# A change to a kernel

A Trainium2 kernel in raw Bass. Each change is traced through the code before it is run; then its result is given, and at the end why.

## The inputs

From the reference program:

~~~python
D_MODEL = 2048
BATCH = 1
SEQ = 512
DEPTH = 2
HEAD_DIM = 64
MIX_WIDTH = D_MODEL // 4
BRANCH_W = MIX_WIDTH // 2
N_HEADS = BRANCH_W // HEAD_DIM
N_IN_PARTS = 8
ROPE_THETA = 10000.0
DIL_PAIRS = ((128, 1), (512, 4), (2048, 16))
DIL_STEPS = 128
MOBA_BLOCK = 256
MOBA_TOPK = 3
DIFF_HEAD_DIM = HEAD_DIM // 2
Q_BLOCK = 128
RMS_EPS = 1e-6
N_ODD = DEPTH // 2
DEPTH_2 = 1
D_MIX = D_MODEL
D_A = D_MIX // 4
D_B = D_MIX // 4
D_C = D_MIX // 4
D_D = D_MIX // 4
GDN_HEAD_DIM = 128
GDN_HEADS = D_A // GDN_HEAD_DIM
GDN_CONV = 4
GDN_CHUNK = 64
GDN_CHUNK_LOG2 = 6
LRU_BLOCKS = 8
LRU_BLOCK_DIM = D_B // LRU_BLOCKS
LRU_CONV = 4
LRU_C = 8.0
SGU_GROUPS = 4
SGU_GROUP_DIM = D_C // SGU_GROUPS
SGU_CHUNK = 128
SCONV_WIDTH = 3
D_FF = (D_MODEL * 11) // 4
FFN_CONV = 3
IN_SIZES = (D_A, D_A, D_A, D_A, GDN_HEADS, GDN_HEADS, D_B, D_B, 2 * D_C, D_D, D_D, D_D)
N_IN = 4 * D_A + 2 * GDN_HEADS + 2 * D_B + 2 * D_C + 3 * D_D
EPS = 1e-6
_drawn_inputs = setup_inputs
def setup_inputs(seed=0):
    out = dict(first_inputs(seed))
    for name, value in second_inputs(seed + 1).items():
        if name != "x":
            out[name + "_2"] = value
    return out
def setup_inputs(seed=0):
    import zlib
    import numpy as np
    out = dict(_drawn_inputs(seed))
    spreads = {}
    factors = {'diff_lam': 3.224,
     'diff_subln_g': 6.403,
     'lru_ba_2': 64.0,
     'lru_bx_2': 33.249,
     'sgu_ln_b_2': 22.615,
     'ffn_conv_b_2': 6.853,
     'lru_conv_b_2': 3.219}
    for name, (base, spread) in spreads.items():
        noise = np.random.default_rng([zlib.crc32(name.encode()), seed]).standard_normal(out[name].shape)
        drawn = base * np.exp(spread * noise) if base else spread * noise
        out[name] = __import__('jax').numpy.asarray(drawn.astype(out[name].dtype))
    for name, factor in factors.items():
        out[name] = (out[name] * factor).astype(out[name].dtype)
    return out
~~~

## The kernel

This version passes the check below. Parts that the changes do not touch are left out, as marked.

~~~python
from contextlib import ExitStack
import numpy as np
import concourse.bass as bass
from concourse import mybir
F32 = mybir.dt.float32
F32R = mybir.dt.float32r
ALU = mybir.AluOpType
ACT = mybir.ActivationFunctionType
AX = mybir.AxisListType.X
P128 = 128
D = 2048
S = 512
KT = D // P128
# ... lines 14 to 18 left out
PAD = 4
D_FF = (D * 11) // 4
SEGS = D_FF // 512
FFT = D_FF // P128
# ... lines 23 to 27 left out
M2_QUADS = dict(lru=2, sgu=2, sc=3, qkvz=4)
# ... lines 29 to 35 left out
G_L = [0, 8]
# ... lines 37 to 45 left out
               ("ffn_conv", 6 * FFT), ("ffn_b", 2 * FFT)]
PARAM = {}
_n = 0
for _name, _size in PARAM_SIZES:
    PARAM[_name] = _n
# ... lines 51 to 57 stand in the diff
CONST = {}
_n = 0
for _name, _size in CONST_SIZES:
    CONST[_name] = _n
    _n += _size
N_CONST = _n
def shape_constants():
    c = np.zeros((P128, N_CONST), np.float32)
    def put(name, a):
        c[:, CONST[name]:CONST[name] + a.shape[1]] = a
    p, f = np.arange(128)[:, None], np.arange(128)[None, :]
    same = (p // 64) == (f // 64)
    put("ident", (p == f).astype(np.float32))
    put("ones", np.ones((128, 128), np.float32))
    put("eps", np.full((128, 1), EPS, np.float32))
    put("one", np.ones((128, 1), np.float32))
    put("halves", (p // 64 == np.arange(2)[None, :]).astype(np.float32))
# ... lines 75 to 91 stand in the diff
    dist = np.concatenate([128 * b + p - f for b in (3, 2, 1, 0)], axis=1)
    put("causal", np.where(dist >= 0, 0.0, NEG).astype(np.float32))
    n = ((dist >= 0) & (dist <= 128)).astype(int) + ((dist >= 0) & (dist % 4 == 0)) + ((dist >= 0) & (dist % 16 == 0))
    put("dilated", np.where(n > 0, np.log(np.maximum(n, 1)) * HEAD ** 0.5, NEG).astype(np.float32))
    put("chunk_tri", (same & (p <= f)).astype(np.float32))
    put("chunk_all", same.astype(np.float32))
    put("half_a", np.broadcast_to(p < 64, (128, 128)).astype(np.float32))
    put("half_b", np.broadcast_to(p >= 64, (128, 128)).astype(np.float32))
    q, g = p % 64, np.arange(64)[None, :]
    put("gdn_masks", np.concatenate([np.where(g >= q, 0.0, NEG), g > q, g == q, 0 * g + 0 * q], axis=1).astype(np.float32))
    put("tri01", (f >= p).astype(np.float32))
# ... lines 103 to 105 left out
        self.eng, self.sem, self.n, self.loop = eng, sem, 0, None
# ... lines 107 to 121 left out
class Beats:
    def __init__(self):
        self.now, self.streams = 0, ()
    def along(self, *streams):
        self.streams = streams
    def until(self, n):
        while self.now < n:
            yield
# ... lines 130 to 137 left out
def two_blocks_kernel(nc, weights, x_in, params, consts, w_ba, alog_dt, lam_rows, sgu_rows, sgu_wsT,
                      lru_wa, lru_wx, out):
    ctx = ExitStack()
    with ctx:
        sems = {}
        def sem(name):
# ... lines 144 to 150 stand in the diff
            return sem(name), n + (IN_LAYER_0[name] if l else 0)
        class Region:
            def __init__(self, at, end):
                self.at, self.end = at, end
            def take(self, name, shape, dt=F32):
                size = int(np.prod(shape[1:])) * 4
                at = self.at
                self.at = (at + size + 31) // 32 * 32
                assert self.at <= self.end, (name, self.at, self.end)
                return nc.alloc_sbuf_tensor_at(name, shape, dt, offset=at)
        BASE, END = 16512, 229344
# ... lines 162 to 170 left out
        squares = top.take("squares", [128, 2, S])
# ... lines 172 to 174 left out
        X0 = top.at
# ... lines 176 to 183 left out
        wl = Region(W0, END)
        proj = wl.take("proj", [128, 16, PAD + S])
        proj_r = nc.alloc_sbuf_tensor_at("proj_r", [128, 16, PAD + S], F32R, offset=W0)
        y_split = [nc.alloc_sbuf_tensor_at(f"y_split{n}", [128, 4, S], F32R, offset=W0 + n * (8 * 4 * (PAD + S) + 128))
# ... lines 188 to 194 stand in the diff
        v_tok = wl.take("v_tok", [128, 4, 256])
        qk_hi0 = wl.take("qk_hi0", [128, S], F32R)
# ... lines 197 to 208 stand in the diff
        row_max, neg_max, den, rden = (small[:, 32 * k:32 * k + 32] for k in range(4))
        lam_sb = small[:, 128:256]
        lam_s = small[:, 256:264]
        lam_prod = small[:, 264:296]
        subln_c = small[:, 296:297]
        Y = nc.alloc_sbuf_tensor_at("Y", [128, 16, S], F32, offset=X0)
# ... lines 215 to 226 left out
        k_be = nc.alloc_sbuf_tensor_at("k_be", [128, 4, S], F32, offset=proj_end)
        w_t = nc.alloc_sbuf_tensor_at("w_t", [128, 4, S], F32, offset=proj_end)
        n_pow = nc.alloc_sbuf_tensor_at("n_pow", [128, 2, S], F32, offset=proj_end + 16 * S)
        nt_pow = nc.alloc_sbuf_tensor_at("nt_pow", [128, 2, S], F32, offset=proj_end + 24 * S)
        N_STATES = 4
        state = nc.alloc_sbuf_tensor_at("state", [128, N_STATES, S], F32, offset=proj_end + 16 * S)
        state_g = nc.alloc_sbuf_tensor_at("state_g", [128, S], F32, offset=ROOT_AT)
        v_new = nc.alloc_sbuf_tensor_at("v_new", [128, 3, 256], F32, offset=proj_end + 32 * S)
        decay = nc.alloc_sbuf_tensor_at("decay", [128, 2, S], F32, offset=(W0 + 12 * (PAD + S) * 4 + 31) // 32 * 32)
        attn_t = nc.alloc_sbuf_tensor_at("attn_t", [128, 2, S], F32, offset=SQUARES_AT)
        gdn_o = nc.alloc_sbuf_tensor_at("gdn_o", [128, 4, S], F32, offset=H0)
        attn_z = nc.alloc_sbuf_tensor_at("attn_z", [128, 4, S], F32, offset=H0 + 4 * KT * S)
        gs0 = nc.alloc_sbuf_tensor_at("gdn_small", [128, 1024], F32, offset=X0)
        gdn_c = nc.alloc_sbuf_tensor_at("gdn_c", [128, 6, 128], F32, offset=X0 + 4096)
        ba_raw = gs0[:, 0:128]
        ba_tok = gs0[:, 128:160]
        beta, gate, g_tmp, exp_g, be, kgs = (gs0[:, 160 + 16 * k:176 + 16 * k] for k in range(6))
# ... lines 244 to 249 left out
        ba_hi = nc.alloc_sbuf_tensor_at("ba_hi", [128, 128], F32R, offset=X0 + 8192 - 1024)
        ba_lo = nc.alloc_sbuf_tensor_at("ba_lo", [128, 128], F32R, offset=X0 + 8192 - 512)
        y2 = nc.alloc_sbuf_tensor_at("y2", [128, 16, S], F32, offset=W0)
        y_acc = nc.alloc_sbuf_tensor_at("y_acc", [128, 16, S], F32, offset=X0)
# ... lines 254 to 261 left out
        w_hi_ahead = nc.alloc_sbuf_tensor_at("w_hi_ahead", [128, UNIT], F32R, offset=W0 + 16 * S * 4)
        w_lo_ahead = nc.alloc_sbuf_tensor_at("w_lo_ahead", [128, UNIT], F32R, offset=W0 + 16 * S * 4 + 4 * UNIT)
        x_back = nc.alloc_sbuf_tensor_at("x_back", [128, 16, S], F32, offset=H0)
        w_hi_end = nc.alloc_sbuf_tensor_at("w_hi_end", [128, 2, UNIT], F32R, offset=H0 + 4 * KT * S)
        w_lo_end = nc.alloc_sbuf_tensor_at("w_lo_end", [128, 2, UNIT], F32R, offset=H0 + 4 * KT * S + 8 * UNIT)
# ... lines 267 to 270 left out
        ps = ctx.enter_context(nc.psum_tensor("ps", [128, 8, 512], F32))
        SS = 7
        rstd_g = squares[:, 0, :]
        ba_rows = squares[0:8, 1, :]
        lru_xc, lru_r, lru_i, lru_a = Y[:, 8:12, :], Y[:, 12:16, :], Y[:, 0:4, :], Y[:, 4:8, :]
        PARTS = (0, 1, 2, 4, 5, 6, 3, 7)
        def weight_unit(n):
            for u0 in U_L:
                if u0 <= n < u0 + U_IN:
                    i = n - u0
                    place, half = (i % 2, i // 2) if i < 4 else (i // 2, i % 2)
                    part = PARTS[place]
                    return u0 + (2 * half + part if part < 2 else 2 * part + half)
            return n
        ROPED = ((0, 1, 2, 3, 8, 9, 10, 11), (0, 1, 2, 3))
        S_STEPS = (((3, 0),), ((2, 0), (0, 384)), ((1, 0),))
        Z_AT = (0, 512, 1024, 1280)
        Z_STEPS = (((0, 0),), ((1, 0), (3, 384)), ((2, 0),))
        def z_of(h):
            return probs[:, 2 * (h % 2) + h // 2, :]
# ... lines 291 to 297 stand in the diff
        NORM_AT, SQRT_AT, DIFF_AT = (74, 108), (75, 109), (79, 111)
        GATE_AT = ((114, 128), (118, 128))
        Y_AT = ((116, 118, 128, 128), (124, 125, 128, 128))
        HI_AT = ((32, 40, 48, 58, 64, 73, 80, 88, 96, 105, 112, 120), (32, 40, 48, 56, 64, 72, 80, 88, 96, 104, 114, 120))
        LO_AT = ((33, 45, 52, 60, 67, 75, 82, 92, 99, 106, 114, 121), (33, 45, 52, 59, 68, 77, 81, 92, 99, 105, 118, 121))
# ... lines 303 to 337 left out
        bank_free = sem("bank_free")
# ... lines 339 to 359 left out
        def _(sp):
# ... lines 361 to 364 left out
            for n in range(2, U_M2):
                sp.wait_ge(w_ready, n + 1)
                sp.dma_start(raw[:, n % 2, :], weights[weight_unit(n)]).then_inc(raw_landed[n % 2], 16)
                for l in range(2):
                    if n in (U_L[l] + 18, U_L[l] + 19):
                        first = 2 * (n - U_L[l] - 18)
                        sp.wait_ge(w_used, U_L[l] + U_IN + 1)
                        if l == 1:
                            sp.wait_ge(sem("x_spilled"), 64)
# ... lines 374 to 390 left out
            for n, t in enumerate(POOL_TILES):
                sp.wait_ge(sem("out_pool"), n + 1)
                sp.dma_start(out[:, t, H2], y_acc[:, t, H2]).then_inc(sem("out_stored"), 16)
            for n, t in enumerate(END_TILES):
# ... lines 395 to 398 left out
        def _(pool):
            order = Order(pool, pool_order)
            def add_squares(stage, tiles, cols=slice(0, S)):
                for t in tiles:
                    if t == 0:
                        continue
                    n = 16 * stage + t
                    pool.wait_ge(sq_ready, n + 1)
                    if t == 1:
                        nc.gpsimd.tensor_tensor(root[:, cols], squares[:, 0, cols], squares[:, 1, cols], ALU.add).then_inc(sq_used, 2)
# ... lines 409 to 426 stand in the diff
                        pool.dma_start(x1[:, 4 * k:4 * k + 4, :], X[:, 4 * k:4 * k + 4, :]).then_inc(sem("x_spilled"), 16)
            pool.wait_ge(x_ready, 2 * 16)
            order.link(pool.memset(proj[:, :, 0:PAD], 0.0))
            order.link(pool.memset(gate_a[:, :, :], 0.0))
            pool.memset(gate_x[:, :, :], 0.0).then_inc(sem("pads_ready"), 1)
            pool.wait_ge(sem("pads_ready"), 1)
            for dst, src in ((gate_a, lru_wa), (gate_x, lru_wx)):
                for b in range(2):
                    pool.dma_start(dst[64 * b:64 * b + 64, :, 64 * b:64 * b + 64],
# ... lines 436 to 441 left out
            for k in range(4):
                pool.dma_start(x_spill[:, 4 * k:4 * k + 4, :], X[:, 4 * k:4 * k + 4, :]).then_inc(sem("x_spilled"), 16)
            pool.wait_ge(sem("mixer_out"), 1)
            for k, name in enumerate(("chunk_tri", "chunk_all", "half_a", "half_b")):
# ... lines 446 to 456 left out
            pool.wait_ge(sem("x_spilled"), 128)
# ... lines 458 to 463 left out
            for k in range(4):
                pool.dma_start(x_spill2[:, 4 * k:4 * k + 4, :], X[:, 4 * k:4 * k + 4, :]).then_inc(sem("x_spilled"), 16)
            pool.wait_ge(sem("x_spilled"), 192)
# ... lines 467 to 476 left out
            for n, t in enumerate(POOL_TILES):
                pool.wait_ge(sem("tile_scaled"), 52 + t + 1)
                nc.gpsimd.tensor_tensor(y_acc[:, t, H2], y_acc[:, t, H2], x_back[:, t, H2], ALU.add).then_inc(sem("out_pool"), 1)
        @block.tensor
        def _(pe):
# ... lines 482 to 488 left out
            def project_unit(u0, g0, i, s, h0, opening=False, beat=None, between=None, spare=None):
# ... lines 490 to 496 left out
                for k in range(8):
# ... lines 498 to 504 left out
                        mm = pe.matmul(o, w_lo[:, s % 2, w], h_hi[:, t, :], start=False, stop=(t == 15))
                    if k == 7:
                        mm.then_inc(w_used, 1)
                    if beat is not None:
# ... lines 509 to 527 stand in the diff
                    if part == 0:
                        pe.wait_ge(bank_free, G_L[l] + (3, 6)[br] + 2)
                        if br == 0:
                            pe.wait_ge(root_ready, l + 1)
                        elif l == 0:
                            pe.wait_ge(*since("o_read", l, 2))
                        else:
                            pe.wait_ge(*since("o_read", l, 2))
                    else:
                        pe.wait_ge(*since("v_tok_ready", l, 2 * br + 1))
                    for tt in (2 * part, 2 * part + 1):
                        for c in range(2):
                            at = 256 * (tt % 2) + 128 * c
                            mm = turn(ps[:, 7, at:at + 128], proj[:, 8 * br + 4 + c, PAD + 128 * tt:PAD + 128 * tt + 128])
                    mm.then_inc(sem("v_turned"), 1)
            def scores(l, n, beat):
                tile, at_hi = q_tile(l, n)
                q_parts = (qk_hi[at_hi][:, :], proj_r[:, tile, PAD:])
                k_parts = (qk_hi[at_hi + 2][:, :], proj_r[:, tile + 2, PAD:])
                for st, blocks in enumerate(S_STEPS):
# ... lines 548 to 555 stand in the diff
                        for kind, (a, b) in enumerate(((0, 0), (0, 1), (1, 0))):
                            for m in range(2):
                                rows = qk_rows(l, n, m)
                                mm = pe.matmul(ps[:, 4 + m, at:at + 128 * (i + 1)], q_parts[a][rows, 128 * i:128 * i + 128],
                                               k_parts[b][rows, 0:128 * (i + 1)], start=(kind == 0), stop=(kind == 2))
                                if kind == 2 and (i, at) == blocks[-1]:
                                    mm.then_inc(sem("sc_done"), 1)
            def turn_probs(l, h, buf, at, beat):
                for f, blocks in enumerate((((0, 0), (0, 1), (0, 2), (0, 3)), ((1, 1), (1, 2), (1, 3), (3, 3)), ((2, 2), (2, 3)))):
# ... lines 565 to 569 left out
                    for c, (kt, i) in enumerate(blocks):
                        mm = turn(ps[:, 6, 128 * c:128 * c + 128], probs[:, buf, Q_OFF[i] + 128 * kt:Q_OFF[i] + 128 * kt + 128])
                    mm.then_inc(sem("turned"), 1)
# ... lines 573 to 599 left out
            def norm_sums(k, beat):
                yield from beat.until(NORM_AT[k])
                pe.wait_ge(sem("oc_sq"), k + 1)
                if k == 1:
                    pe.wait_ge(*since("o_read", 1, 3))
                pe.matmul(ps[:, 7, :], attn_c[:, 0, :], squares[:, 0, :], start=True, stop=True).then_inc(sem("oc_sums"), 1)
            def stick_scores(j, st):
                blocks = Z_STEPS[st]
                if (j, st) == (0, 0):
                    pe.wait_ge(bank_free, G_L[1] + 5 + 2)
                    pe.wait_ge(*since("sc_read", 1, 24))
# ... lines 611 to 624 left out
            def stick_suffix(h):
# ... lines 626 to 630 left out
                for kt in range(4):
                    at = Z_AT[kt]
                    n = 512 - 128 * kt
                    for k2 in range(kt, 4):
                        o = at % 512 + 128 * (k2 - kt)
                        for part in range(2):
                            mm = pe.matmul(ps[:, 4 + at // 512, o:at % 512 + n], sums_r[:, 0 if k2 == kt else 1, :],
                                           sp_split[:, part, Z_OFF[k2]:Z_OFF[k2] + 512 - 128 * k2],
                                           start=(k2 == kt and part == 0), stop=(k2 == 3 and part == 1))
# ... lines 640 to 663 left out
            def project_out(l, beat):
                pe.wait_ge(w_ready, U_L[l] + U_IN + 3)
                for j in range(4):
                    pe.wait_ge(bank_free, G_L[l] + (7 if j < 2 else 8) + 2)
# ... lines 668 to 683 left out
                        if j < 3:
                            mm.then_inc(sem("out_tile"), 1)
                        else:
                            mm.then_inc(w_used, 1)
# ... lines 688 to 697 stand in the diff
                    project_unit(U_L[l], G_L[l], s // 4, s % 4, 16 * l, opening=(s < 4), beat=beat)
                    if s == 2:
                        sum_squares(l)
                project_out(l, beat)
# ... lines 702 to 798 left out
            def delta_rule(beat):
# ... lines 800 to 860 left out
                for i, (b0, use) in enumerate(((6, C_Q), (4, F_Q))):
# ... lines 862 to 871 left out
                for i, (b0, use) in enumerate(((6, C_W), (4, F_W))):
# ... lines 873 to 884 left out
                for i, (b0, use) in enumerate(((6, C_U), (4, F_U))):
# ... lines 886 to 907 left out
            beat.along(delta_rule(beat))
# ... lines 909 to 1042 left out
            def project_y_last():
                pe.wait_ge(w_ready, U_WO2 + 12 + 3 + 3)
                for half, cols in enumerate((H1, H2)):
# ... lines 1046 to 1057 left out
            def sum_y(half, cols):
# ... lines 1059 to 1061 left out
                for j in range(2):
# ... lines 1063 to 1066 left out
                    mm = pe.matmul(o, ones, squares[:, j, cols], start=False, stop=(j == 1))
# ... lines 1068 to 1144 left out
            def sum_half(half, cols):
# ... lines 1146 to 1150 left out
                pe.matmul(ps[:, half, H1], ones, squares[:, 1, cols], start=False, stop=True).then_inc(sem("sq_summed"), 1)
# ... lines 1152 to 1173 left out
        def _(act):
# ... lines 1175 to 1181 left out
            def square(n, t_ap):
                if n >= 2:
                    act.wait_ge(sq_used, n - 1)
                A(squares[:, n % 2, :], t_ap, ACT.Square).then_inc(sq_ready, 1)
# ... lines 1186 to 1221 left out
            def round_qk(l, beat):
                for n, t in enumerate(ROPED[l]):
                    yield from beat.until(ROPE_AT[n] + 3)
                    if n == 2:
                        act.wait_ge(h_ready, 16 * l + 16)
                        if l == 1:
                            act.wait_ge(sem("x_spilled"), 64)
                    if n == 3:
                        act.wait_ge(rstd_ready, l + 1)
                    if n == 4:
                        act.wait_ge(*since("sc_done", l, 12))
                    act.wait_ge(*since("roped", l, n + 1))
                    A(qk_hi[n % 4][:, :], proj[:, t, PAD:], ACT.Copy).then_inc(sem("qk_hi_ready"), 1)
            def take_values(l, br, beat):
                for part in range(2):
                    yield from beat.until(V_AT[l][br] + 2 * part + 1)
                    act.wait_ge(*since("v_turned", l, 2 * br + part + 1))
# ... lines 1239 to 1249 left out
            def take_pt(l, h, pt, at, free, beat):
                for f, (a, n) in ((0, (0, 512)), (2, (1024, 256))):
# ... lines 1252 to 1254 left out
                    act.wait_ge(*since("turned", l, 3 * h + f + 1))
# ... lines 1256 to 1263 left out
            def diff_values(n, beat):
# ... lines 1265 to 1277 left out
                A(squares[:, 0, :], o, ACT.Square).then_inc(sem("oc_sq"), 1)
                yield from beat.until(SQRT_AT[k])
                act.wait_ge(sem("oc_sums"), k + 1)
                A(squares[:, 0, :], ps[:, 7, :], ACT.Sqrt, bias=eps_c, scale=1.0 / HEAD).then_inc(sem("oc_root"), 1)
            def silus(l, br, beat):
                yield from beat.until(GATE_AT[l][br])
                t = 8 * br + 6
                if br == 0:
                    act.wait_ge(bank_free, G_L[l] + 7 + 2)
                    A(proj[:, t:t + 2, PAD:], proj[:, t:t + 2, PAD:], ACT.Silu).then_inc(sem("gates"), 1)
                else:
                    for j in range(2):
                        if j == 0:
                            act.wait_ge(sem("gate_tiles"), l + 1)
                        else:
                            act.wait_ge(bank_free, G_L[l] + 8 + 2)
# ... lines 1294 to 1303 left out
            def lam_exps(beat):
# ... lines 1305 to 1308 left out
                act.wait_ge(*since("roped", 1, 4))
# ... lines 1310 to 1351 left out
            for l in range(2):
# ... lines 1353 to 1359 left out
                if l == 0:
                    beat.along(round_qk(l, beat), take_values(l, 0, beat), take_values(l, 1, beat),
                               *(pair_values(n, beat) for n in range(4)), *(exps(l, n, beat) for n in range(4)),
                               silus(l, 0, beat), silus(l, 1, beat), *(round_y(l, k, beat) for k in range(4)))
                else:
                    beat.along(lam_exps(beat), round_qk(l, beat), take_values(l, 0, beat),
# ... lines 1366 to 1489 left out
            def take_w_and_u():
                for i, (b0, use) in enumerate(((6, C_W), (4, F_W))):
# ... lines 1492 to 1494 left out
                for i, (b0, use) in enumerate(((6, C_U), (4, F_U))):
# ... lines 1496 to 1594 left out
            def square_half(half, j):
                cols = (H1, H2)[half]
                act.wait_ge(sq_used, 77 + j)
                A(squares[:, j, cols], ps[:, 2 + 2 * half + j, cols], ACT.Square).then_inc(sq_ready if half else sem("sq_half"), 1)
# ... lines 1599 to 1676 left out
            for half, cols in enumerate((H1, H2)):
                for t in range(16):
# ... lines 1679 to 1685 left out
                    A(squares[:, n % 2, cols], y_acc[:, t, cols], ACT.Square).then_inc(sq_ready, 1)
# ... lines 1687 to 1690 left out
        def _(dve):
# ... lines 1692 to 1718 left out
                low_part(t, t, par("g0", t))
                if t in (7, 11):
                    step_lo(0, t // 4 - 1)
            def rope(l, beat):
# ... lines 1723 to 1737 stand in the diff
                    dve.wait_ge(*since("qk_hi_ready", l, n + 1))
                    V.tensor_tensor(proj_r[:, t, PAD:], proj[:, t, PAD:], qk_hi[n % 4][:, :].bitcast(F32),
                                    ALU.subtract).then_inc(sem("qk_split"), 1)
            def mask_scores(l, n, beat):
                mask, scale = (n // 2, HEAD ** -0.5) if l == 0 else (1, 32 ** -0.5)
                for st, blocks in enumerate(S_STEPS):
                    yield from beat.until(PAIR_AT[l][n] + 2 * st + 1)
                    if st == 0 and n == 0:
                        dve.wait_ge(sem("attn_c_landed"), 16 * 7)
                        dve.wait_ge(sq_ready, 16 * l + 16)
                        if l == 1:
                            dve.wait_ge(sem("x_spilled"), 64)
                    if st == 0 and n >= 2:
                        dve.wait_ge(*since("turned", l, (6, 3)[l] * (n - 1)))
                    for m in range(2):
                        h = 2 * n + m
                        dve.wait_ge(*since("sc_done", l, 6 * n + 2 * st + m + 1))
                        for i, at in blocks:
                            ins = V.tensor_tensor_reduce(
                                out=probs[:, h % 4, Q_OFF[i]:Q_OFF[i] + 128 * (i + 1)], in0=ps[:, 4 + m, at:at + 128 * (i + 1)],
                                in1=mask_sb[:, mask, 128 * (3 - i):512], scale=scale, scalar=-3.0e38, op0=ALU.add,
                                op1=ALU.max, accum_out=row_max[:, 4 * h + i:4 * h + i + 1])
                        ins.then_inc(sem("sc_read"), 1)
                dve.wait_ge(*since("sc_read", l, 6 * n + 6))
                V.tensor_scalar(neg_max[:, 8 * n:8 * n + 8], row_max[:, 8 * n:8 * n + 8], -1.0, None,
                                ALU.mult).then_inc(sem("neg_max"), 1)
            def take_pt(l, h, pt, at, free, beat):
# ... lines 1765 to 1767 left out
                dve.wait_ge(*since("turned", l, 3 * h + 2))
# ... lines 1769 to 1779 left out
            def combine(n, beat):
# ... lines 1781 to 1792 left out
                for i in range(4):
                    b = slice(Q_OFF[i], Q_OFF[i] + 128 * (i + 1))
                    ins = V.scalar_tensor_tensor(out=probs[:, (0, 2, 0, 3)[n], b], in0=probs[:, b0 + 1, b],
                                                 scalar=rden[:, 8 * n + 4 + i:8 * n + 5 + i],
                                                 in1=probs[:, b0, b], op0=ALU.mult, op1=ALU.add)
                ins.then_inc(sem("normed"), 1)
                yield from take_pt(1, n, n % 2, PAIR_AT[1][n] + 12, n // 2, beat)
            def lam_value(beat):
                lambda_init = 0.8 - 0.6 * float(np.exp(-0.3))
                yield from beat.until(32)
                dve.wait_ge(sem("attn_c_landed"), 16 * 7)
                for k in range(2):
                    V.tensor_tensor_reduce(out=lam_prod, in0=lam_sb[:, 64 * k:64 * k + 32],
                                           in1=lam_sb[:, 64 * k + 32:64 * k + 64], scale=1.0, scalar=0.0,
                                           op0=ALU.mult, op1=ALU.add, accum_out=lam_s[:, k:k + 1])\
# ... lines 1808 to 1813 left out
                order.link(V.tensor_scalar(lam_s[:, 5:6], lam_s[:, 4:5], -lambda_init, None, ALU.add))
            def norm_diff(k, beat):
# ... lines 1816 to 1819 left out
                order.link(V.reciprocal(squares[:, 0, :], squares[:, 0, :]))
                V.scalar_tensor_tensor(out=o, in0=o, scalar=subln_c, in1=squares[:, 0, :], op0=ALU.mult,
# ... lines 1822 to 1836 left out
            def stick_z(j, st):
                if j == 1 and st == 0:
                    dve.wait_ge(sem("sp_split"), 2)
                for m in range(2):
                    if (j, st) == (0, 0):
                        dve.wait_ge(*(since("normed", 1, 4) if m else since("turned", 1, 9)))
# ... lines 1843 to 1847 left out
            def stick_abs(h):
                z = z_of(h)
                dve.wait_ge(sem("z_read"), 8 * (h // 2) + 7 + h % 2)
                if h < 2:
                    dve.wait_ge(*since("turned", 1, 12))
# ... lines 1853 to 1856 left out
            def stick_sp(h):
# ... lines 1858 to 1860 left out
                order.link(V.scalar_tensor_tensor(out=L, in0=z, scalar=0.0, in1=L, op0=ALU.max, op1=ALU.add))
# ... lines 1862 to 1869 left out
            def stick_log(h):
# ... lines 1871 to 1879 left out
                for kt in range(4):
                    b = z[:, Z_OFF[kt]:Z_OFF[kt] + 128]
                    ins = V.tensor_tensor(b, b, attn_c[:, 3, :], ALU.add)
# ... lines 1883 to 1903 left out
            for l in range(2):
                def take(place):
                    dve.wait_ge(w_used, U_L[l] + 2 * place + 1 + 2)
                    for j in range(2):
                        ins = V.tensor_tensor(proj[:, 2 * PARTS[place] + j, PAD:PAD + S], ps[:, 2 * (place % 2) + j, :],
                                              rstd[:, :], ALU.mult)
                        if place == 7 and j == 0:
                            ins.then_inc(sem("gate_tiles"), 1)
                    ins.then_inc(bank_free, 1)
# ... lines 1913 to 1922 left out
                if l == 0:
                    beat.along(rope(l, beat), low_qk(l, beat), *(normalise(n, m, beat) for n in range(4) for m in range(2)),
                               *(mask_scores(l, n, beat) for n in range(4)), *(finish_y(l, k, beat) for k in range(4)))
                else:
                    beat.along(lam_value(beat), rope(l, beat), low_qk(l, beat), *(combine(n, beat) for n in range(4)),
# ... lines 1928 to 1941 left out
                for q in range(4):
                    if q:
                        step_lo(U_L[l] + U_IN, q)
                    for j in range(4):
# ... lines 1946 to 1951 left out
                        V.tensor_tensor(X[:, t, :], x_res[:, t, :], ps[:, OUT_BANKS[j], :], ALU.add).then_inc(x_ready, 1)
# ... lines 1953 to 1964 left out
            def conv(outs, ins, taps, pad, last, bias=None):
                n = len(taps[0])
                for k in range(n):
                    for r, (o, x) in enumerate(zip(outs, ins)):
                        xk = x[:, pad - n + 1 + k:pad - n + 1 + k + S]
                        if k == 0:
                            ins_ = V.tensor_scalar(o, xk, taps[r][0], bias[r] if bias else None, ALU.mult,
                                                   ALU.add if bias else ALU.bypass)
                        else:
                            ins_ = V.scalar_tensor_tensor(out=o, in0=xk, scalar=taps[r][k], in1=o, op0=ALU.mult, op1=ALU.add)
# ... lines 1975 to 1979 left out
            def group_add(k, sq):
                for t in range(1, 4):
                    dve.wait_ge(sem("group_sq"), 4 * k + t + 1)
                    ins = V.tensor_tensor(sq[:, 0, :], sq[:, 0, :], sq[:, t, :], ALU.add)
# ... lines 1984 to 2023 left out
            order.link(V.tensor_tensor(lru_s[:, 16:20], lru_s[:, 12:16], lru_s[:, 4:8], ALU.add))
# ... lines 2025 to 2030 left out
            def lru_conv(taps):
                for k in taps:
                    for t in range(4):
                        o, x, w = lru_xc[:, t, :], proj[:, t, PAD - 3 + k:PAD - 3 + k + S], par("lru_conv", 4 * t + k)
                        if k == 0:
                            ins = V.tensor_scalar(o, x, w, par("lru_b", t), ALU.mult, ALU.add)
                        else:
                            ins = V.scalar_tensor_tensor(out=o, in0=x, scalar=w, in1=o, op0=ALU.mult, op1=ALU.add)
# ... lines 2039 to 2042 left out
            for n in range(2):
                for s in range(4):
                    step(U_SGU + 4 * n, s, 8 + 4 * n)
                    if (n, s) == (0, 0):
                        dve.wait_ge(bank_free, G_SGU + 2)
                        dve.wait_ge(sem("x_spilled"), 128)
# ... lines 2049 to 2051 left out
                    if (n, s) == (1, 1):
                        dve.wait_ge(sem("lru_a"), 4)
                        dve.wait_ge(sem("lru_tanh"), 4)
                        for half in range(2):
                            a, r = lru_a[:, 2 * half:2 * half + 2, :], lru_r[:, 2 * half:2 * half + 2, :]
                            order.link(V.tensor_tensor(lru_a2[:, :, :], a, a, ALU.mult))
                            ins = V.scalar_tensor_tensor(out=r, in0=lru_a2[:, :, :], scalar=1.0, in1=r, op0=ALU.add, op1=ALU.mult)
# ... lines 2059 to 2064 left out
                    if (n, s) == (1, 3):
# ... lines 2066 to 2068 left out
                        for t in range(4):
                            ins = V.tensor_tensor_scan(lru_xc[:, t, :], lru_a[:, t, :], lru_i[:, t, :], 0.0,
                                                       ALU.mult, ALU.add)
# ... lines 2072 to 2075 left out
            for n in range(3):
                for s in range(4):
# ... lines 2078 to 2093 left out
                    if (n, s) == (1, 2):
# ... lines 2095 to 2101 left out
                        V.tensor_tensor(Y[:, 12:16, :], Y[:, 12:16, :], bm(sgu_sb[:, 1, :], 4), ALU.add)\
# ... lines 2103 to 2106 left out
                    if (n, s) == (2, 1):
                        for g in range(4):
                            dve.wait_ge(sem("sgu_mixed"), g + 1)
                            ins = V.tensor_tensor(Y[:, 8 + g, :].rearrange("p (n t) -> p n t", t=128),
                                                  ps[:, 4 + g, :].rearrange("p (n t) -> p n t", t=128),
                                                  bm(sgu_sb[:, 2, 128 * g:128 * g + 128], 4), ALU.add)
# ... lines 2113 to 2145 left out
            def take_turned():
# ... lines 2147 to 2149 left out
                V.tensor_tensor(g_tmp.rearrange("p (i c) -> p c i", i=2), ba_tok.rearrange("p (c f) -> p c f", f=4)[:, :, 2:4],
                                bm(alog_sb[:, 2:4], 8), ALU.add).then_inc(sem("a_dt"), 1)
# ... lines 2152 to 2168 left out
            def decay_logs():
# ... lines 2170 to 2173 left out
                for i in range(2):
                    dve.wait_ge(read[4 + i], F_DECAY)
                    V.tensor_tensor(b64(decay[:, i, :]), b64(decay[:, i, :]), bm(mask64, 8), ALU.add).then_inc(sem("decay_log"), 1)
# ... lines 2177 to 2186 left out
            def first_powers():
# ... lines 2188 to 2201 left out
                for i in range(2):
                    dve.wait_ge(read[4 + i], F_KK)
                    V.tensor_tensor(b64(inv_t[:, i, :]), b64(nt_pow[:, i, :]), bm(ident64, 8), ALU.add).then_inc(sem("inv_ready"), 1)
# ... lines 2205 to 2212 left out
            def add_power(it):
                for i in range(2):
                    dve.wait_ge(full[4 + i], F_INV + 2 * it)
                    V.tensor_tensor(inv_t[:, i, :], inv_t[:, i, :], ps[:, 4 + i, :], ALU.add).then_inc(read[4 + i], 1)
# ... lines 2217 to 2383 left out
            def add_half(half, t):
                cols = (H1, H2)[half]
                dve.wait_ge(sem("tile_scaled"), 4 * half + t + 1)
                V.scalar_tensor_tensor(out=X[:, t, cols], in0=y2[:, t, cols], scalar=par("post_mix", t), in1=X[:, t, cols],
                                       op0=ALU.mult, op1=ALU.add).then_inc(x_ready, 1)
# ... lines 2389 to 2396 left out
            def add_y(t):
# ... lines 2398 to 2400 left out
                V.scalar_tensor_tensor(out=X[:, t, :], in0=y2[:, t, :], scalar=par("post_mix", t), in1=X[:, t, :],
                                       op0=ALU.mult, op1=ALU.add).then_inc(x_ready, 1)
# ... lines 2403 to 2424 left out
            def add_square(t):
                n = 80 + t
                dve.wait_ge(sq_ready, n + 1)
                if t == 1:
                    V.tensor_tensor(root[:, :], squares[:, 0, :], squares[:, 1, :], ALU.add).then_inc(sq_used, 2)
                else:
                    dve.wait_ge(sq_used, n)
                    V.tensor_tensor(root[:, :], root[:, :], squares[:, t % 2, :], ALU.add).then_inc(sq_used, 1)
# ... lines 2433 to 2442 left out
            def ffn_group(seg, b, c, par_, finish=True, hid=hid):
                dve.wait_ge(bank_free, seg * 4 + (G_FFN + 2 * b + c + 3))
                dst = f_val if c else f_gate
# ... lines 2446 to 2468 left out
            def ffn_down(u, seg, before):
                for q in range(4):
# ... lines 2471 to 2475 left out
                    for j in range(4):
# ... lines 2477 to 2480 left out
                        V.tensor_tensor(y_acc[:, 4 * q + j, :], y_acc[:, 4 * q + j, :], ps[:, 4 + j, :],
                                        ALU.add).then_inc(down_free, 1)
# ... lines 2483 to 2493 left out
            V.scalar_tensor_tensor(out=root[:, :], in0=mean_2, scalar=EPS * D, in1=ps[:, SS, :], op0=ALU.mult,
                                   op1=ALU.add).then_inc(sem("mean_ready"), 1)
# ... lines 2496 to 2522 left out
            def add_down(half, t, cols):
                dve.wait_ge(down_tile, 12 * (SEGS - 1) + 16 * half + t + 1)
                V.tensor_tensor(y_acc[:, t, cols], y_acc[:, t, cols], ps[:, 4 + t % 4, H1], ALU.add).then_inc(down_free, 1)
# ... lines 2526 to 2528 left out
            def add_x(half, t, cols):
                dve.wait_ge(sem("tile_scaled"), 36 + 16 * half + t + 1)
                V.tensor_tensor(y_acc[:, t, cols], y_acc[:, t, cols], x_back[:, t, cols], ALU.add).then_inc(sem("out_tiles"), 1)
# ... lines 2532 to 2630 left out
~~~

## The check

Each version is built for the chip and then run in the instruction-level simulator with its race detector on. The run must end, and the outputs must be finite and agree with the reference within bounds. A version can fail by a data race, a semaphore race, a deadlock, NaN or inf, wrong values, a read of memory that it has not written, or a refusal by the build. The simulator fills memory that was never written with NaN and refuses most reads of bytes that still belong to an earlier tile.

## Change 1, to the kernel above

~~~diff
--- before.py
+++ after.py
@@ -51,7 +51,7 @@
     _n += _size
 N_PARAM = _n
 CONST_SIZES = [("ident", 128), ("ones", 128), ("eps", 1), ("one", 1), ("halves", 2), ("quarters", 4),
-               ("rot0", 128), ("rot1", 128), ("suffix", 128), ("before01", 128), ("notbefore", 128),
+               ("suffix", 128), ("before01", 128), ("notbefore", 128),
                ("dilated", 512), ("causal", 512), ("cos0", 512), ("sin0", 512), ("cos1", 512), ("sin1", 512),
                ("chunk_tri", 128), ("chunk_all", 128), ("half_a", 128), ("half_b", 128),
                ("gdn_masks", 256), ("tri01", 128)]
@@ -75,17 +75,11 @@
     put("quarters", (p // 32 == np.arange(4)[None, :]).astype(np.float32))
     for n, dim in ((0, 64), (1, 32)):
         half = dim // 2
-        rot = np.zeros((128, 128), np.float32)
-        for i in range(128):
-            if i % dim < half:
-                rot[i + half, i] = -1.0
-            else:
-                rot[i - half, i] = 1.0
-        put(f"rot{n}", rot)
+        sign = np.where(p % dim < half, -1.0, 1.0)
         inv = np.float32(10000.0) ** (-np.arange(half, dtype=np.float32) / np.float32(half))
         ang = np.arange(S, dtype=np.float32)[None, :] * inv.astype(np.float32)[np.arange(128) % half][:, None]
         put(f"cos{n}", np.cos(ang).astype(np.float32))
-        put(f"sin{n}", np.sin(ang).astype(np.float32))
+        put(f"sin{n}", (sign * np.sin(ang)).astype(np.float32))
     put("suffix", (p >= f).astype(np.float32))
     put("before01", (p < f).astype(np.float32))
     put("notbefore", np.where(p < f, 0.0, NEG).astype(np.float32))
@@ -144,7 +138,7 @@
             if name not in sems:
                 sems[name] = ctx.enter_context(nc.semaphore(name))
             return sems[name]
-        IN_LAYER_0 = dict(rope_c_landed=48, rotated=8, rot_read=8, roped=8, qk_hi_ready=8, qk_split=8, sc_done=24,
+        IN_LAYER_0 = dict(rope_c_landed=32, rotated=16 * 16, rot_read=8, roped=8, qk_hi_ready=8, qk_split=8, sc_done=24,
                           sc_read=24, neg_max=4, l_probs=32, normed=8, turned=24, pt_read=24, v_turned=4,
                           v_tok_ready=4, l_o=4, o_read=4, gates=3, y1=4, y1_hi_ready=4, y1_ready=4)
         def since(name, l, n):
@@ -188,7 +182,6 @@
                    for n in range(2)]
         cos_sb = wl.take("cos_sb", [128, S])
         sin_sb = wl.take("sin_sb", [128, S])
-        rotation = wl.take("rotation", [128, 128])
         mask_sb = wl.take("mask_sb", [128, 2, 512])
         attn_c = wl.take("attn_c", [128, 4, 128])
         small = wl.take("small", [128, 320])
@@ -197,12 +190,12 @@
         qk_hi1 = wl.take("qk_hi1", [128, S], F32R)
         xl = Region(X0, H0)
         probs = xl.take("probs", [128, 4, 1280])
+        rotated = nc.alloc_sbuf_tensor_at("rotated", [128, 4, S], F32, offset=X0)
         probs_t_at = xl.at
         probs_t = xl.take("probs_t", [128, 2, 1280])
         qk_hi2 = xl.take("qk_hi2", [128, S], F32R)
         qk_hi3 = nc.alloc_sbuf_tensor_at("qk_hi3", [128, S], F32R, offset=ROOT_AT)
         qk_hi = (qk_hi0, qk_hi1, qk_hi2, qk_hi3)
-        rot_sin = squares
         sp_split = nc.alloc_sbuf_tensor_at("sp_split", [128, 2, 1280], F32R, offset=probs_t_at)
         sums_r = nc.alloc_sbuf_tensor_at("sums_r", [128, 2, 128], F32R, offset=SQUARES_AT + 4 * S)
         x_res = nc.alloc_sbuf_tensor_at("x_res", [128, KT, S], F32, offset=H0 + 4 * KT * S)
@@ -291,7 +284,8 @@
         def log_of(h):
             return probs[:, 2 * (h % 2) + 1 - h // 2, :]
         Z_BANKS = ((4, 5), (4, 5), (6, 4))
-        ROPE_AT = (34, 36, 38, 40, 82, 84, 86, 88)
+        ROPE_AT = (33, 35, 38, 40, 82, 84, 86, 88)
+        ROPE_HALF = (32, 16)
         V_AT = ((52, 99), (52, 100))
         PAIR_AT = ((46, 61, 93, 108), (46, 55, 64, 73))
         STICK_AT = (84, 103)
@@ -409,18 +403,35 @@
                     else:
                         pool.wait_ge(sq_used, n)
                         nc.gpsimd.tensor_tensor(root[:, cols], root[:, cols], squares[:, t % 2, cols], ALU.add).then_inc(sq_used, 1)
+            def swap_halves(l, pair):
+                half = ROPE_HALF[l]
+                t = ROPED[l][2 * pair]
+                pool.wait_ge(bank_free, G_L[l] + (1, 2, 4, 5)[pair] + 2)
+                for r in range(0, P128, half):
+                    r2 = r + half if r % (2 * half) == 0 else r - half
+                    pool.dma_start(rotated[r:r + half, 2 * (pair % 2):2 * (pair % 2) + 2, :],
+                                   proj[r2:r2 + half, t:t + 2, PAD:PAD + S]).then_inc(sem("rotated"), 16)
             add_squares(0, range(16))
             for l in range(2):
                 if l == 1:
                     pool.wait_ge(sem("roped"), 8)
-                for dst, name, n in ((rotation[:, :], f"rot{l}", 128), (cos_sb[:, :], f"cos{l}", 512), (sin_sb[:, :], f"sin{l}", 512)):
+                for dst, name, n in ((cos_sb[:, :], f"cos{l}", 512), (sin_sb[:, :], f"sin{l}", 512)):
                     pool.dma_start(dst, consts[:, CONST[name]:CONST[name] + n]).then_inc(sem("rope_c_landed"), 16)
-                if l == 0:
+                if l == 1:
+                    pool.wait_ge(sem("x_spilled"), 64)
+                    swap_halves(l, 0)
+                    swap_halves(l, 1)
+                else:
+                    swap_halves(l, 0)
                     for dst, name, n in ((mask_sb[:, 0, :], "dilated", 512), (mask_sb[:, 1, :], "causal", 512),
                                          (attn_c[:, 0, :], "chunk_all", 128), (attn_c[:, 1, :], "suffix", 128),
                                          (attn_c[:, 2, :], "before01", 128), (attn_c[:, 3, :], "notbefore", 128)):
                         pool.dma_start(dst, consts[:, CONST[name]:CONST[name] + n]).then_inc(sem("attn_c_landed"), 16)
                     pool.dma_start(lam_sb, lam_rows.partition_broadcast(128)).then_inc(sem("attn_c_landed"), 16)
+                    swap_halves(l, 1)
+                    pool.wait_ge(sem("turned"), 6)
+                    swap_halves(l, 2)
+                    swap_halves(l, 3)
                 for k in range(4):
                     add_squares(l + 1, range(4 * k, 4 * k + 4))
                     if l == 0:
@@ -509,19 +520,6 @@
                         beat.go()
                     if between is not None and between[0] == k:
                         sum_squares(between[1])
-            def rope(l, beat):
-                for n, t in enumerate(ROPED[l]):
-                    yield from beat.until(ROPE_AT[n])
-                    if n == 0:
-                        pe.wait_ge(*since("rope_c_landed", l, 16 * 3))
-                        pe.wait_ge(bank_free, G_L[l] + 2 + 2)
-                    if n == 4:
-                        pe.wait_ge(bank_free, G_L[l] + 5 + 2)
-                        pe.wait_ge(*since("sc_read", l, 12))
-                    if n >= 2:
-                        pe.wait_ge(*since("rot_read", l, n - 1))
-                    pe.matmul(ps[:, 4 + n % 2, :], rotation[:, :], proj[:, t, PAD:PAD + S], start=True,
-                              stop=True).then_inc(sem("rotated"), 1)
             def turn_values(l, br, beat):
                 for part in range(2):
                     yield from beat.until(V_AT[l][br] + 2 * part)
@@ -548,8 +546,6 @@
                     yield from beat.until(PAIR_AT[l][n] + 2 * st)
                     if st == 0:
                         pe.wait_ge(*since("qk_split", l, 8 if l == 0 and n >= 2 else 4))
-                        if l == 0 or n == 0:
-                            pe.wait_ge(*since("rot_read", l, 8 if n >= 2 else 4))
                     if 6 * n + 2 * st >= 1:
                         pe.wait_ge(*since("sc_read", l, 6 * n + 2 * st))
                     for i, at in blocks:
@@ -688,10 +684,10 @@
             for l in range(2):
                 beat = Beats()
                 if l == 0:
-                    beat.along(rope(l, beat), turn_values(l, 0, beat), turn_values(l, 1, beat),
+                    beat.along(turn_values(l, 0, beat), turn_values(l, 1, beat),
                                *(scores(l, n, beat) for n in range(4)), *(pair_values(n, beat) for n in range(4)))
                 else:
-                    beat.along(rope(l, beat), turn_values(l, 0, beat), norm_sums(0, beat), norm_sums(1, beat),
+                    beat.along(turn_values(l, 0, beat), norm_sums(0, beat), norm_sums(1, beat),
                                *(scores(l, n, beat) for n in range(4)), *(diff_values(n, beat) for n in range(4)),
                                turn_values(l, 1, beat), stick(0, beat), stick(1, beat))
                 for s in range(U_IN):
@@ -1723,15 +1719,14 @@
                 for n, t in enumerate(ROPED[l]):
                     tile = proj[:, t, PAD:PAD + S]
                     yield from beat.until(ROPE_AT[n] + 1)
-                    if n % 4 == 0:
-                        dve.wait_ge(bank_free, G_L[l] + (5 if n else 2) + 2)
-                        dve.wait_ge(*since("rope_c_landed", l, 16 * 3))
-                    dve.wait_ge(*since("rotated", l, n + 1))
-                    V.tensor_tensor(rot_sin[:, n % 2, :], ps[:, 4 + n % 2, :], sin_sb[:, :], ALU.mult)\
-                     .then_inc(sem("rot_read"), 1)
+                    if n == 0:
+                        dve.wait_ge(*since("rope_c_landed", l, 16 * 2))
+                    dve.wait_ge(*since("rotated", l, 16 * (P128 // ROPE_HALF[l]) * (n // 2 + 1)))
+                    part = rotated[:, n % 4, :]
+                    V.tensor_tensor(part, part, sin_sb[:, :], ALU.mult).then_inc(sem("rot_read"), 1)
                     order.link(V.tensor_tensor(tile, tile, cos_sb[:, :], ALU.mult))
                     dve.wait_ge(*since("rot_read", l, n + 1))
-                    V.tensor_tensor(tile, tile, rot_sin[:, n % 2, :], ALU.add).then_inc(sem("roped"), 1)
+                    V.tensor_tensor(tile, tile, part, ALU.add).then_inc(sem("roped"), 1)
             def low_qk(l, beat):
                 for n, t in enumerate(ROPED[l]):
                     yield from beat.until(ROPE_AT[n] + 4)
~~~

### Trace

1. The hunks, in order.
   - CONST_SIZES drops `rot0` and `rot1`. `shape_constants` drops the matrix and folds the sign into `sin0` and `sin1`.
   - IN_LAYER_0: `rope_c_landed` 48 to 32, `rotated` 8 to 256.
   - SBUF: `rotation` goes. `rotated` [128,4,512] is placed at X0, over `probs`. The alias `rot_sin` of `squares` goes.
   - ROPE_AT shifts, and ROPE_HALF = (32, 16) is new.
   - Pool: `swap_halves` issues DMAs proj to `rotated`, each adding 16 to `rotated`. Its calls are placed around the constant loads, with waits on `x_spilled` and `turned`.
   - PE: the `rope` generator goes (banks 4, 5), with the `rot_read` waits in `scores` and the two list entries.
   - DVE: `rope` reads `rotated` in SBUF instead of PSUM.

2. Is the arithmetic of the rotation kept? The old matrix gave out[i] = -x[i+half] for the low half and +x[i-half] for the high half. The new copy with half 32 fills rows 0..31 from 32..63, rows 32..63 from 0..31, and ends with rows 96..127 from 64..95. The sign -1 for `p % dim < half` sits in sin. For layer 1, half is 16 and dim 32, so eight copies cover 128 rows. The values agree.

3. Do the counts agree? Layer 0 has 4 pairs × 4 copies × 16 = 256, equal to `rotated=16 * 16`. The layer 0 waits are 64·(n//2+1): 64, 64, 128, 128, 192, 192, 256, 256. Layer 1 has 2 × 8 × 16 = 256, with waits 256+128 and 256+256. `rope_c_landed` is 2 loads, 32 per layer, and the waits are 32 and 64. The totals are right.

4. Does each copy read filled tiles? PARTS = (0, 1, 2, 4, 5, 6, 3, 7): tiles 0,1 are place 0, tiles 2,3 place 1, tiles 8,9 place 3, tiles 10,11 place 4. `turn_values` uses `G_L[l] + 3 + 2` for tiles 4,5 at place 2, so place p corresponds to G_L + p + 1 + 2. The offsets (1, 2, 4, 5) match places 0, 1, 3, 4. Layer 1 uses only pairs 0 and 1. The source is written before it is read.

5. Who else owns the bytes of `rotated`? It takes 8192 bytes from X0: all of probs slot 0 (5120 bytes) and 3072 bytes of slot 1. In layer 0, X in that place has been read for the normalisation before place 0 can be taken, since `take` multiplies by `rstd`, which needs all squares, and the full projection needs every h tile. Before layer 1, `x_spilled` 64 precedes. For pairs 2 and 3, heads 0 and 1 held slots 0 and 1; `pool.wait_ge(sem("turned"), 6)` is three increments for each of those two heads, so PE has finished reading them. Heads 4 and 5 rewrite the slots only after `sc_done`, hence after `qk_split` 8 and `roped` 8. Heads 0 and 1 first write after `qk_split` 4. Closed, provided each rope wait really means that its pair has landed.

6. Do the removed PE waits leave banks 4, 5 open? Rope no longer writes them, and the `sc_read` waits in `scores` stay. In layer 1 the first score waits for `qk_split` 4, behind DVE work of that layer; DVE reads the layer 0 scores in these banks ahead of that in its own program. The printed lines show no new conflict.

7. Can a cycle arise? Pool's pair 2 waits for `turned` 6, which comes from heads 0 and 1, needing only rope steps 0 to 3. Step n=4 is at beat 83, long after pair 0 at 46. Pool's `add_squares(1, ...)` follows the end of layer 0 anyway. In layer 1 Pool waits for `roped` 8, which needs only pairs 0 to 3 already issued. No cycle.

8. Is the DVE chain inside one step ordered? The product `part * sin_sb` is written in place and adds 1 to `rot_read`; the sum waits for `rot_read` n+1. The cosine product goes through `order.link`. Operands are fp32 in SBUF at full partitions; copies are [32 or 16, 2, 512] with no cast. Legal.

9. What does the partial wait on `rotated` mean? `dve.wait_ge(*since("rotated", l, 16 * (P128 // ROPE_HALF[l]) * (n // 2 + 1)))` asks for 64 at n=0, while pair 1's four copies increment the same semaphore. Is pair 1 held until pair 0 has landed? Pool between them only issues the seven `attn_c_landed` DMAs and waits for `bank_free` at G_L + 2 + 2. Nothing on Pool waits for `rotated`.

10. Could the DVE wait itself hold back pair 1? `bank_free` is raised by `take(1)` on DVE. The old DVE rope, at beat 35 with n=0, waited for `G_L[l] + 2 + 2`, a value that DVE itself raises, so `take(1)` stood ahead of it in DVE's program. The new wait is at beat 34. With 16 units of 8 beats, place 1 ends at beat 32, so `take(1)` still very probably precedes; the exact DVE beat placement is in left-out lines. Pair 1 can then be in flight while 64 is awaited.

11. The later pairs repeat it. For n=4 the wait is 192 at beat 83, and pair 3 is released by place 4, about beat 80; the old n=4 wait for G_L + 5 + 2 on DVE at beat 83 confirms that `take(4)` comes first. In layer 1, pair 0 awaits 256 + 128 while pair 1 adds up to 128 more under the same conditions. Pair 2 is the exception, held by `turned` 6 behind the 128 wait.

12. Does sharing Pool's queue save this? The Trainium skill's page on DMA says the opposite: each DMA raises its semaphore by 16 single steps from engines that finish independently, and with two DMAs in flight on one semaphore the count can be filled by the later one while the earlier still has data to land. So 64 can be met with one of pair 0's copies unfinished. The old code waited for whole totals (48 of `rope_c_landed`, 112 of `attn_c_landed`), and `raw_landed[n % 2]` uses one semaphore per slot.

13. Weighing: arithmetic, counts, aliasing and cycles hold. The fault is the partial threshold on `rotated`, which increments of different DMAs can meet. The data race on `rotated` and `proj` would only follow from it. The forecast is a semaphore race reported at the DVE's wait, with a remaining chance that the detector treats copies of one queue as ordered.

Verdict before the run: it fails with a semaphore race (chance of passing: 24 in 100).

### Result

The version failed with a semaphore race.

~~~text
SemaphoreRace: DVE (I-12125) waits for semaphore $137 rotated >= 64, which can be met by Pool (I-375) (incremented it to 16), Pool (I-376) (incremented it to 32), Pool (I-377) (incremented it to 48), Pool (I-378) (incremented it to 64) and also by Pool (I-377) (incremented it to 48), Pool (I-378) (incremented it to 64), Pool (I-387) (incremented it to 80), Pool (I-388) (incremented it to 96): on hardware the wait may pass after either.
~~~

## Why change 1 failed

Another version passed the same check. Against the failing version:

~~~diff
--- before.py
+++ after.py
@@ -138,7 +138,7 @@
             if name not in sems:
                 sems[name] = ctx.enter_context(nc.semaphore(name))
             return sems[name]
-        IN_LAYER_0 = dict(rope_c_landed=32, rotated=16 * 16, rot_read=8, roped=8, qk_hi_ready=8, qk_split=8, sc_done=24,
+        IN_LAYER_0 = dict(rope_c_landed=32, rotated_0=128, rotated_1=128, rot_read=8, roped=8, qk_hi_ready=8, qk_split=8, sc_done=24,
                           sc_read=24, neg_max=4, l_probs=32, normed=8, turned=24, pt_read=24, v_turned=4,
                           v_tok_ready=4, l_o=4, o_read=4, gates=3, y1=4, y1_hi_ready=4, y1_ready=4)
         def since(name, l, n):
@@ -410,7 +410,7 @@
                 for r in range(0, P128, half):
                     r2 = r + half if r % (2 * half) == 0 else r - half
                     pool.dma_start(rotated[r:r + half, 2 * (pair % 2):2 * (pair % 2) + 2, :],
-                                   proj[r2:r2 + half, t:t + 2, PAD:PAD + S]).then_inc(sem("rotated"), 16)
+                                   proj[r2:r2 + half, t:t + 2, PAD:PAD + S]).then_inc(sem(f"rotated_{pair % 2}"), 16)
             add_squares(0, range(16))
             for l in range(2):
                 if l == 1:
@@ -1721,7 +1721,7 @@
                     yield from beat.until(ROPE_AT[n] + 1)
                     if n == 0:
                         dve.wait_ge(*since("rope_c_landed", l, 16 * 2))
-                    dve.wait_ge(*since("rotated", l, 16 * (P128 // ROPE_HALF[l]) * (n // 2 + 1)))
+                    dve.wait_ge(*since(f"rotated_{n // 2 % 2}", l, 16 * (P128 // ROPE_HALF[l]) * (n // 4 + 1)))
                     part = rotated[:, n % 4, :]
                     V.tensor_tensor(part, part, sin_sb[:, :], ALU.mult).then_inc(sem("rot_read"), 1)
                     order.link(V.tensor_tensor(tile, tile, cos_sb[:, :], ALU.mult))
~~~

In layer 0, `swap_halves` issues four DMAs for pair 0 and four for pair 1, each with `.then_inc(sem("rotated"), 16)`. For n=0 and n=1 the DVE waits for `16 * (P128 // ROPE_HALF[l]) * (n // 2 + 1)` = 16 × 4 × 1 = 64. Between the two calls Pool waits only for `bank_free`, never for `rotated`, so both sets can be in flight. The message names it: 64 is met by I-375 to I-378, and also by I-377, I-378, I-387 and I-388, with I-375 and I-376 unfinished. The deciding rule is in the message and on the Trainium skill's DMA page: when DMAs in flight share a semaphore, a partial count does not say whose data landed.

The repair's lines `sem(f"rotated_{pair % 2}")` and `since(f"rotated_{n // 2 % 2}", ...)`, with `rotated_0=128, rotated_1=128`, give neighbouring pairs separate semaphores. Each wait is then for all that was issued on its semaphore: in layer 0 pairs 2 and 3 are issued only after `turned` 6, which depends on the rotated tiles of pairs 0 and 1, and layer 1's pairs only after `roped` 8. This is a cure.

A chip could be harmed: the DVE could multiply bytes of `rotated` before they land (not run); the page reports stale reads in this pattern. The old matmul increments came from PE, in order, so partial counts were sound there.

The trace in hindsight. The forecast was right. Step 9 decided it, with step 12 supplying the rule; the message's groups match its 64 and four copies per pair. In step 11 the 192 and the beat 83 follow from printed lines, but "pair 3 is released by place 4, about beat 80" rests partly on left-out beat code. Step 10 likewise rests on unprinted DVE placement ("very probably"). The message settles that pair 1 can overlap the wait for 64, and the doubt in step 13 about one queue.

To carry over. When in-order engine increments are replaced by DMA increments, check every wait below the total issued so far: if a later DMA's increment on that semaphore is ordered neither after the wait nor after the increments that the wait counts, the count does not identify which data landed.
